# A change to a kernel

A Trainium2 kernel in Tile for eight cores. Each change is traced through the code before it is run; then its result is given, and at the end why.

## The inputs

From the reference program:

~~~python
D_MODEL = 1024
BATCH = 1
SEQ = 1024
DEPTH = 1
SSM_EXPAND = 2
SSM_D_INNER = SSM_EXPAND * D_MODEL
SSM_HEADDIM = 64
SSM_HEADS = SSM_D_INNER // SSM_HEADDIM
SSM_GROUPS = 4
SSM_HEADS_PER_GROUP = SSM_HEADS // SSM_GROUPS
SSM_STATE = 128
SSM_CONV = 4
SSM_CHUNK = 128
SSM_CONV_DIM = SSM_D_INNER + 2 * SSM_GROUPS * SSM_STATE
SSM_DT_MIN = 0.001
SSM_DT_MAX = 0.1
ATTN_HEADS = 16
ATTN_KV_HEADS = 2
ATTN_HEADDIM = 64
ATTN_GROUP = ATTN_HEADS // ATTN_KV_HEADS
WINDOW = 128
REL_BUCKETS = 32
REL_MAX_DIST = 128
D_FF = 2816
FFN_CONV = 3
DEEPNORM_ALPHA = (2.0 * DEPTH) ** 0.25
DEEPNORM_BETA = (8.0 * DEPTH) ** -0.25
LN_EPS = 1e-5
RMS_EPS = 1e-5
Z_COLS = SSM_D_INNER
XBC_COLS = SSM_CONV_DIM
DT_COLS = SSM_HEADS
Q_COLS = ATTN_HEADS * ATTN_HEADDIM
KV_COLS = ATTN_KV_HEADS * ATTN_HEADDIM
GATE_COLS = 2 * D_MODEL
IN_COLS = Z_COLS + XBC_COLS + DT_COLS + Q_COLS + 2 * KV_COLS + GATE_COLS
kernel_name = 'hybrid_ssd_swa_sink_convffn_deepnorm'
~~~

The reference program's inputs, by name, type and shape, before any split over the cores:

~~~text
x: bfloat16 [1, 1024, 1024]
rel_bias: bfloat16 [32, 16]
w_in: bfloat16 [1, 1024, 8480]
b_gate: bfloat16 [1, 2048]
ssm_conv_w: bfloat16 [1, 4, 3072]
ssm_conv_b: bfloat16 [1, 3072]
ssm_dt_bias: bfloat16 [1, 32]
ssm_a_log: bfloat16 [1, 32]
ssm_d: bfloat16 [1, 32]
ssm_norm_w: bfloat16 [1, 2048]
attn_sinks: bfloat16 [1, 16]
w_branch_ssm: bfloat16 [1, 2048, 1024]
w_branch_attn: bfloat16 [1, 1024, 1024]
w_mix_out: bfloat16 [1, 1024, 1024]
ln1_g: bfloat16 [1, 1024]
ln1_b: bfloat16 [1, 1024]
w_up: bfloat16 [1, 1024, 5632]
ffn_conv_w: bfloat16 [1, 3, 5632]
ffn_conv_b: bfloat16 [1, 5632]
w_down: bfloat16 [1, 2816, 1024]
ln2_g: bfloat16 [1, 1024]
ln2_b: bfloat16 [1, 1024]
~~~

## The kernel

This version passes the check below. Parts that the changes do not touch are left out, as marked.

~~~python
import contextlib
import math
import numpy as np
import concourse.bass as bass
from concourse import mybir
from concourse.libnrt import get_dma_mask_from_physical, logical_to_physical_core_id
BF = mybir.dt.bfloat16
F32 = mybir.dt.float32
ACT = mybir.ActivationFunctionType
ALU = mybir.AluOpType
AX = mybir.AxisListType
ds = bass.ds
ALPHA = 2.0 ** 0.25
NEG = -1.0e30
GROUPS = [list(range(8))]
def input_shard_spec():
    c8 = (None, ("core_a", "core_b", "hbm"))
    return {k: c8 for k in ("b_gate", "ssm_norm_w", "ssm_dt_bias", "ssm_a_log", "ssm_d", "attn_sinks", "rel_bias")}
def _bucket(n):
    if n < 16:
        return n
    v = np.float32(np.log(np.float32(n / 16.0))) / np.float32(math.log(128 / 16)) * np.float32(16)
    return min(31, 16 + int(v))
def kernel(tc, ins, outs):
# ... lines 25 to 28 left out
    with tc.sbuf_pool(name="const", bufs=1) as cp, \
            tc.sbuf_pool(name="big", bufs=1) as bp, \
            tc.psum_pool(name="ps", bufs=1) as pp, \
            tc.tile_pool(name="dr", bufs=1, space=bass.MemoryType.DRAM) as dp:
        KB = 4096
        ph1 = contextlib.ExitStack()
        wp = ph1.enter_context(tc.sbuf_pool(name="first", bufs=2))
        def w1(shape, dt, name):
            return wp.tile(shape, dt, name=name, bufs=1)
        def big(name, shape, off, dt=BF):
            return bp.tile(shape, dt, name=name, offset=off)
        def ps(tag, shape, dt=F32, bufs=None):
            return pp.tile(shape, dt, name=tag, tag=tag, bufs={"mm": 2, "R": 2, "tr": 1, "y": 1, "cs": 1, "sp": 1}[tag])
        def after(dma, inst):
            tc.add_manual_dep(dma.ins, inst.ins.name,
                              mybir.DependencyInfo(mybir.DependencyClass.Sync, mybir.DependencyReason.DATA))
        def mm(o, l, r, start, stop):
            return nc.tensor.matmul(o, lhsT=l, rhs=r, start=start, stop=stop, skip_group_check=True)
        xst = [big(f"xst{i}", [128, 1024], i * 2048) for i in range(8)]
        xT = big("xT", [128, 2, 8, 512], 4 * KB)
# ... lines 49 to 64 left out
        E_PE, E_DVE, E_ACT, E_SP = (mybir.EngineType.PE, mybir.EngineType.DVE, mybir.EngineType.Activation, mybir.EngineType.SP)
        region = contextlib.ExitStack()
        region.enter_context(tc.manual_schedule(engines={E_PE, E_DVE, E_ACT, E_SP}))
        ident = cp.tile([128, 128], BF, name="ident")
        cw5 = w1([128, 384], BF, "cw5")
        nc.vector.memset(cw5[:], 0.0)
        seq = cp.tile([128, 3, 32], F32, name="seq")
        nc.vector.memset(seq[:, 0, :], 1.0)
        nc.vector.memset(ident[:], 0.0)
        nc.vector.tensor_tensor_scan(out=seq[:, 1, :], data0=seq[:, 0, :], data1=seq[:, 0, :], initial=0.0, op0=ALU.mult, op1=ALU.add)
        nc.vector.transpose(out=seq[:, 2, :], in_=seq[:, 1, :])
        for g in range(0, 128, 32):
            nc.vector.tensor_tensor(out=ident[g:g + 32, g:g + 32], in0=seq[g:g + 32, 1, :], in1=seq[g:g + 32, 2, :], op=ALU.is_equal)
        lead = w1([128, 1], F32, "lead")
        nc.scalar.activation(out=lead[:], in_=cw5[:, 0:1], func=ACT.Exp)
        xr = x[0].rearrange("(t p) d -> t p d", p=128)
        for i in range(4):
            nc.sync.dma_start(out=xst[i][:], in_=xr[i])
        par = cp.tile([128, 3, 4], BF, name="par")
        pwarm = ps("cs", [128, 512])
        def warm(n):
            for _ in range(n):
                mm(pwarm[:, 0:128], ident[:], ident[:], True, True)
        for _ in range(7):
            mm(pwarm[:, 0:384], cw5[:, 0:128], cw5[:], True, True)
        pid = nc.partition_id()
        grp = pid // 2
# ... lines 92 to 94 left out
        for j, (off, n, p0) in enumerate(((pid * 256, 256, 0), (bco + 2048, 128, 256))):
            nc.gpsimd.dma_start(out=cw5[0:4, p0:p0 + n], in_=cw[0][:, ds(off, n)])
            nc.gpsimd.dma_start(out=cw5[4:5, p0:p0 + n], in_=cb_[:, ds(off, n)])
        nc.gpsimd.dma_start(out=cw5[6:7, 0:256], in_=ins["b_gate"][:, :])
        nc.gpsimd.dma_start(out=cw5[5:6, 0:256], in_=ins["ssm_norm_w"][:, :])
        rb = cp.tile([32, 2], BF, name="rb")
        nc.gpsimd.dma_start(out=rb[:], in_=ins["rel_bias"][:, :])
        sink = cp.tile([128, 2], BF, name="sink")
        nc.gpsimd.dma_start(out=sink[:], in_=ins["attn_sinks"][:, :].to_broadcast([128, 2]))
        for k in (0, 4):
            nc.sync.dma_start(out=w_xs[:, k:k + 4, :], in_=wv[:, k:k + 4, ds(pid * 256 + 2048, 256)])
        nc.sync.dma_start(out=w_bc[:], in_=wv[:, :, ds(bco + 4096, 128)])
        for j, nme in enumerate(("ssm_dt_bias", "ssm_a_log", "ssm_d")):
            nc.sync.dma_start(out=par[:, j, :], in_=ins[nme][:, :].to_broadcast([128, 4]))
        nc.sync.dma_start(out=w_dt[:], in_=wv[:, :, ds(pid * 4 + 5120, 4)])
        for i in range(4, 8):
            nc.sync.dma_start(out=xst[i][:], in_=xr[i])
        nc.sync.dma_start(out=w_q[:], in_=wv[:, :, ds(pid * 128 + 5152, 128)])
        nc.sync.dma_start(out=w_kk[:, :, 0:64], in_=wv[:, :, ds(kvh * 64 + 6176, 64)])
        nc.sync.dma_start(out=w_kk[:, :, 64:128], in_=wv[:, :, ds(kvh * 64 + 6304, 64)])
        nc.sync.dma_start(out=w_z[:], in_=wv[:, :, ds(pid * 256, 256)])
        wdma = [nc.sync.dma_start(out=w_g[:], in_=wv[:, :, ds(pid * 256 + 6432, 256)])]
        def wload(dst, src, dep=None, ahead=2):
            d = nc.sync.dma_start(out=dst, in_=src)
            after(d, wdma[-ahead] if len(wdma) >= ahead else wdma[-1])
            if dep is not None:
                after(d, dep)
            wdma.append(d)
        pcol = w1([32, 1], F32, "pcol")
        nc.gpsimd.iota(pcol[:], pattern=[[0, 1]], base=0, channel_multiplier=1, allow_small_or_imprecise_dtypes=True)
        cwT = cp.tile([128, 3, 8], F32, name="cwT")
        idx = big("idx", [32, 384], 32 * KB + 0, F32)
        gmask = big("gmask", [128, 384], 32 * KB + 1536, F32)
        gsb = big("gsb", [128, 2, 384], 32 * KB + 3072, BF)
        bias = w1([128, 2, 256], BF, "bias")
        selc = w1([128, 32], BF, "selc")
        upper = big("upper", [128, 128], 32 * KB + 5888, F32)
        lows = big("lows", [128, 128], 32 * KB + 6400, F32)
        ones = big("ones", [128, 128], 32 * KB + 6912, F32)
        ones_b = cp.tile([128, 128], BF, name="ones_b")
        hl = w1([128, 128], BF, "hl")
        nhl = w1([128, 128], BF, "nhl")
        maskc = hl
        for t, v in ((selc, 0.0), (upper, 1.0), (lows, 1.0), (ones, 1.0), (ones_b, 1.0), (nhl, 0.0), (maskc, 0.0)):
            nc.vector.memset(t[:], v)
        nc.vector.memset(pre[:, :, 0:3], 0.0)
        nc.vector.memset(idx[:], -1.0)
        nc.vector.memset(gmask[:], NEG)
        nc.vector.memset(gmask[:, 128:256], 0.0)
        for base in (0, -32):
            nc.gpsimd.affine_select(out=selc[:], in_=selc[:], compare_op=ALU.not_equal, fill=1.0, base=base,
                                    pattern=[[-1, 32]], channel_multiplier=1)
        nc.gpsimd.affine_select(out=upper[:], in_=upper[:], compare_op=ALU.is_ge, fill=0.0, base=0,
                                pattern=[[1, 128]], channel_multiplier=-1)
        nc.gpsimd.affine_select(out=lows[:], in_=lows[:], compare_op=ALU.is_gt, fill=0.0, base=0,
                                pattern=[[-1, 128]], channel_multiplier=1)
        sel = w1([128, 32, 128], BF, "sel")
        nc.gpsimd.affine_select(out=maskc[:], in_=maskc[:], compare_op=ALU.is_ge, fill=NEG, base=128,
                                pattern=[[1, 128]], channel_multiplier=-2)
        for base in (128, 127):
            nc.gpsimd.affine_select(out=nhl[:], in_=nhl[:], compare_op=ALU.not_equal, fill=1.0, base=base,
                                    pattern=[[1, 128]], channel_multiplier=-2)
        nc.gpsimd.tensor_copy(out=sel[0:64], in_=selc[0:64].unsqueeze(2).to_broadcast([64, 32, 128]))
        def bucket_index():
            u = 128
            while u < 256:
                bkt = _bucket(255 - u)
                e = u
                while e < 256 and _bucket(255 - e) == bkt:
                    e += 1
                nc.vector.memset(idx[:, u:e], float(bkt))
                u = e
        region.close()
        region = contextlib.ExitStack()
        region.enter_context(tc.manual_schedule(engines={E_PE, E_DVE, E_ACT}))
        def proj(w, c0, half, done, dep=None):
            p = ps("mm", [128, 512])
            for k in range(8):
                m = mm(p[:], w[:, k, c0:c0 + 128], xT[:, half, k, :], k == 0, k == 7)
                kept_mm[0] = m
                if dep is not None:
                    after(m, kept[dep])
                if k == 7:
                    done(p)
                yield
        kept_mm = [None]
        kept_act = [None]
        conv_src = ((w_xs, 0), (w_xs, 128), (w_bc, 0))
        conv_dst = (xsT[:, 0, :], xsT[:, 1, :], bcm[:])
        def pre_proj(b, half):
            def done(p):
                if b == 1:
                    nc.vector.tensor_copy(out=pre[:, b, 3 + half * 512:3 + (half + 1) * 512], in_=p[:])
                else:
                    nc.scalar.copy(out=pre[:, b, 3 + half * 512:3 + (half + 1) * 512], in_=p[:])
            return proj(conv_src[b][0], conv_src[b][1], half, done)
        def conv(b, half, tag="mm", late=None):
            hs = slice(half * 512, (half + 1) * 512)
            pc = ps(tag, [128, 512])
            for j in range(4):
                mm(pc[:], diag[:, b * 4 + j, :], pre[:, b, half * 512 + j:half * 512 + j + 512], j == 0, j == 3)
                if j == 3:
                    th = wp.tile([128, 512], BF, name="th")
                    ch = wp.tile([128, 512], BF, name="ch")
                    nc.scalar.activation(out=th[:], in_=pc[:], func=ACT.Tanh, bias=cwT[:, b, 4:5], scale=1.0)
                    nc.scalar.activation(out=ch[:], in_=pc[:], func=ACT.Identity, bias=cwT[:, b, 4:5], scale=1.0)
                    def end():
                        return nc.vector.scalar_tensor_tensor(out=conv_dst[b][:, hs], in0=th[:], scalar=1.0, in1=ch[:], op0=ALU.add, op1=ALU.mult)
                    if late is None:
                        end()
# ... lines 205 to 207 left out
        def proj_q(half, late=None):
            hs = slice(half * 512, (half + 1) * 512)
            def done(p):
                def end():
                    nc.vector.tensor_scalar(out=qz[0:64, 0, hs], in0=p[0:64, :], scalar1=0.125, scalar2=None, op0=ALU.mult)
                    nc.vector.tensor_scalar(out=qz[64:128, 1, hs], in0=p[64:128, :], scalar1=0.125, scalar2=None, op0=ALU.mult)
                if late is None:
                    end()
                else:
                    late.append(end)
            return proj(w_q, 0, half, done)
        def proj_z(b, half):
            hs = slice(half * 512, (half + 1) * 512)
            def done(p):
                th = wp.tile([128, 512], BF, name="th")
                nc.scalar.activation(out=th[:], in_=p[:], func=ACT.Tanh, scale=0.5)
                nc.vector.scalar_tensor_tensor(out=zT[:, b, hs], in0=th[:], scalar=1.0, in1=p[:], op0=ALU.add, op1=ALU.mult)
            return proj(w_z, b * 128, half, done)
        def proj_g(b, half):
            def done(p):
                th = wp.tile([128, 512], BF, name="th")
                kept_act[0] = nc.scalar.activation(out=th[:], in_=p[:], func=ACT.Tanh, bias=cwT[:, b, 6:7], scale=0.5)
                nc.vector.tensor_scalar(out=gsend[:, half * 4:(half + 1) * 4, b * 128:(b + 1) * 128],
                                        in0=th[:].rearrange("p (c t) -> p c t", t=128), scalar1=0.5, scalar2=0.5, op0=ALU.mult, op1=ALU.add)
            return proj(w_g, b * 128, half, done)
        def run(g):
            for _ in g:
                pass
        def swap_bc(half):
            hs = slice(half * 512, (half + 1) * 512)
            with tc.collective(replica_groups=GROUPS, shared_outs=[bc[:, :, hs]], sems=1, stream=f"bc{half}") as cc:
                for arm in tc.SwitchCoreId([mybir.EngineType.Pool], n=128):
                    me = arm.logical % 8
                    tr, total = [], 0
                    for r in (me - me % 2, me - me % 2 + 1):
                        phys = logical_to_physical_core_id(arm.logical - me + r)
                        mask = get_dma_mask_from_physical(arm.pa.phys, phys)
                        half_mask = sum(1 << e for e in [e for e in range(16) if mask >> e & 1][(r % 2)::2])
                        tr.append(bass.RemoteDMATransfer(src=bcm[:, hs], dst=bass.Dst(bc[:, me % 2, hs], rid=arm.pa.rid, pnc=phys % 8, write_sem=cc.sems[0].sem),
                                                         dma_engine_mask=half_mask))
                        back = get_dma_mask_from_physical(phys, arm.pa.phys)
                        total += len([e for e in range(16) if back >> e & 1][(me % 2)::2])
                    cc.remote_dma_fused(tr)
                    cc.wait_inc(cc.sems[0], total, acquire=[bc[:, :, hs]])
        def transpose_x(i):
            pa, pb = ps("R", [128, 5, 128], BF), ps(("tr", "y")[i % 2], [128, 3, 128], BF)
            for k in range(8):
                nc.tensor.transpose(pa[:, k, :] if k < 5 else pb[:, k - 5, :], xst[i][:, k * 128:(k + 1) * 128], ident[:])
            nc.vector.tensor_copy(out=xT[:, i // 4, 0:5, i % 4 * 128:i % 4 * 128 + 128], in_=pa[:])
            nc.scalar.copy(out=xT[:, i // 4, 5:8, i % 4 * 128:i % 4 * 128 + 128], in_=pb[:])
        dt = cp.tile([128, 8, 4], F32, name="dt")
        parf = cp.tile([128, 3, 4], F32, name="parf")
        kvown = w1([128, 256], BF, "kvown")
        vown = big("vown", [128, 2, 192], 32 * KB + 7424)
        q0 = (pid % 4) // 2 * 4096 + (pid % 2) * 256
        xTf = xT[:].rearrange("p h k t -> p (h k t)")
        def proj_kv():
            p = ps("y", [128, 256])
            for k in range(8):
                mm(p[:], w_kk[:, k, :], xTf[:, ds(q0 + k * 512, 256)], k == 0, k == 7)
            nc.vector.tensor_copy(out=kvown[:], in_=p[:])
        def turn_v():
            p = ps("sp", [128, 2, 128], BF)
            for c in range(2):
                nc.tensor.transpose(p[:, c, :], kvown[:, c * 128:(c + 1) * 128], ident[:])
            nc.vector.tensor_copy(out=vown[:, :, 64:128], in_=p[:, :, 64:128])
        def swap_kv():
            with tc.collective(replica_groups=GROUPS, shared_outs=[kk[:], vz[:]], sems=1, stream="kv") as cc:
                for arm in tc.SwitchCoreId([mybir.EngineType.Pool], n=128):
                    me = arm.logical % 8
                    tr, total = [], 0
                    for r in range(me - me % 4, me - me % 4 + 4):
                        phys = logical_to_physical_core_id(arm.logical - me + r)
                        mask = get_dma_mask_from_physical(arm.pa.phys, phys)
                        engines = [e for e in range(16) if mask >> e & 1]
                        a, b = me % 4 * 256, me % 4 * 2
                        for t, (src, dst) in enumerate(((kvown[0:64], kk[0:64, a:a + 256]), (kvown[0:64], kk[64:128, a:a + 256]),
                                                            (vown[:], vz[:, b:b + 2, :]))):
                            tr.append(bass.RemoteDMATransfer(src=src, dst=bass.Dst(dst, rid=arm.pa.rid, pnc=phys % 8, write_sem=cc.sems[0].sem),
                                                             dma_engine_mask=sum(1 << e for e in engines[4 * (r % 4) + t:4 * (r % 4) + (t + 1, 4)[t == 2]])))
                        back = get_dma_mask_from_physical(phys, arm.pa.phys)
                        engines = [e for e in range(16) if back >> e & 1]
                        total += len(engines[4 * (me % 4):4 * (me % 4) + 4])
                    cc.remote_dma_fused(tr)
                    cc.wait_inc(cc.sems[0], total, acquire=[kk[:], vz[:]])
        def proj_dt():
            p = ps("tr", [128, 8, 4])
            for c in range(8):
                for k in range(8):
                    mm(p[:, c, :], xT[:, c // 4, k, c % 4 * 128:c % 4 * 128 + 128], w_dt[:, k, :], k == 0, k == 7)
            nc.vector.tensor_tensor(out=dt[:], in0=p[:], in1=parf[:, 0, :].unsqueeze(1).to_broadcast([128, 8, 4]), op=ALU.add)
        transpose_x(0)
        transpose_x(1)
        transpose_x(2)
        transpose_x(3)
        warm(4)
        xdp = [w1([128, 2, 256], BF, f"xdp{i}") for i in range(2)]
        hp = [w1([128, 2, 256], BF, f"hp{i}") for i in range(3)]
        av = w1([128, 4], F32, "av")
        nc.scalar.activation(out=av[:], in_=par[:, 1, :], func=ACT.Exp)
        bucket_index()
        nc.vector.tensor_copy(out=parf[:], in_=par[:])
        nc.vector.memset(vown[:], 0.0)
        adt = w1([128, 128], F32, "adt")
        nc.vector.memset(adt[:], 0.0)
        for t in xdp + hp:
            nc.vector.memset(t[:], 0.0)
        nc.gpsimd.memset(qz[:], 0.0)
        nc.vector.tensor_copy(out=sel[64:128], in_=maskc[64:128].unsqueeze(1).to_broadcast([64, 32, 128]))
        run(pre_proj(0, 0))
        run(pre_proj(1, 0))
        run(pre_proj(2, 0))
        transpose_x(4)
        transpose_x(5)
        pcw = ps("sp", [128, 3, 128], BF)
        for b in range(3):
            nc.tensor.transpose(pcw[:, b, :], cw5[:, b * 128:(b + 1) * 128], ident[:])
        nc.vector.tensor_scalar(out=cwT[:], in0=pcw[:, :, 0:8], scalar1=0.5, scalar2=None, op0=ALU.mult)
        nc.vector.tensor_copy(out=cwT[:, :, 5:6], in_=pcw[:, :, 5:6])
        def make_diag(b):
            for j in range(4):
                nc.vector.tensor_scalar(out=diag[:, b * 4 + j, :], in0=ident[:], scalar1=cwT[:, b, j:j + 1], scalar2=None, op0=ALU.mult)
        make_diag(2)
        make_diag(0)
        rbb = big("rbb", [32, 2, 128], 32 * KB + 5376, BF)
        nc.vector.tensor_copy(out=rbb[:], in_=rb[:].unsqueeze(2).to_broadcast([32, 2, 128]))
        oneh = big("oneh", [32, 384], 32 * KB + 4608, BF)
        nc.vector.tensor_scalar(out=oneh[:], in0=idx[:], scalar1=pcol[:], scalar2=None, op0=ALU.is_equal)
        qlate = []
        run(proj_q(0, qlate))
        late = []
        run(conv(2, 0, "mm", late))
        transpose_x(6)
        transpose_x(7)
        late[0]()
        swap_bc(0)
        nc.scalar.activation(out=lead[:], in_=lead[:], func=ACT.Softplus)
        scr = dp.tile([2, 49152], BF, name="scr")
        for h in range(2):
            pg = ps(("cs", "sp")[h], [128, 384])
            mm(pg[:], rbb[:, h, :], oneh[:], True, True)
            nc.vector.tensor_tensor(out=gsb[:, h, :], in0=pg[:], in1=gmask[:], op=ALU.add)
            nc.sync.dma_start(out=scr[h, :].rearrange("(q j) -> q j", j=384), in_=gsb[:, h, :])
        for h in range(2):
            bias_in = nc.sync.dma_start(out=bias[:, h, :], in_=scr[h, 127:127 + 383 * 128].rearrange("(q j) -> q j", j=383)[:, 0:256])
        qlate[0]()
        proj_dt()
        dtf = dt[:].rearrange("p c h -> p (c h)")
        nc.scalar.activation(out=dtf, in_=dtf, func=ACT.Softplus)
        proj_kv()
        late = []
        run(conv(0, 0, "R", late))
        for k in range(2):
            nc.vector.scalar_tensor_tensor(out=adt[:, k * 32:(k + 1) * 32].rearrange("p (c h) -> p c h", h=4), in0=dt[:], scalar=-1.0,
                                           in1=av[:].unsqueeze(1).to_broadcast([128, 8, 4]), op0=ALU.mult, op1=ALU.mult)
        turn_v()
        swap_kv()
        make_diag(1)
        pa = ps("cs", [128, 192])
        mm(pa[:, 0:128], adt[:], upper[:], True, True)
        mm(pa[:, 128:160], lows[:], adt[:, 0:32], True, True)
        mm(pa[:, 160:192], ones[:], adt[:, 0:32], True, True)
        nc.vector.tensor_copy(out=hl[:], in_=pa[:, 0:128])
        nc.vector.tensor_tensor(out=hl[32:64, :], in0=pa[32:64, 0:128], in1=hl[32:64, :], op=ALU.subtract)
        nc.vector.tensor_scalar(out=nhl[0:64], in0=hl[0:64], scalar1=-1.0, scalar2=None, op0=ALU.mult)
        dend = cp.tile([128, 8, 4], F32, name="dend")
        cdec = cp.tile([128, 8, 4], F32, name="cdec")
        nc.scalar.activation(out=dend[:].rearrange("p c h -> p (c h)"), in_=pa[:, 128:160], func=ACT.Exp)
        nc.scalar.activation(out=cdec[:].rearrange("p c h -> p (c h)"), in_=pa[:, 160:192], func=ACT.Exp)
        gate = late[0]()
        nc.vector.tensor_tensor(out=dend[:], in0=dend[:], in1=dt[:], op=ALU.mult)
        run(conv(1, 0, "R"))
        sinkf = cp.tile([128, 2], F32, name="sinkf")
        nsink = cp.tile([128, 2], F32, name="nsink")
        nc.vector.tensor_copy(out=sinkf[:], in_=sink[:])
        nc.vector.tensor_scalar(out=nsink[:], in0=sinkf[:], scalar1=-1.0, scalar2=None, op0=ALU.mult)
        lneg = [w1([128, 2, 256], F32, f"lneg{i}") for i in range(2)]
        for t in lneg:
            nc.vector.tensor_copy(out=t[:, :, 0:1], in_=nsink[:].unsqueeze(2))
        dD = w1([128, 2, 128], BF, "dD")
        for h in range(4):
            c0 = (h % 2) * 64
            nc.vector.tensor_scalar(out=dD[:, h // 2, c0:c0 + 64], in0=ident[:, c0:c0 + 64],
                                    scalar1=parf[:, 2, h:h + 1], scalar2=None, op0=ALU.mult)
        ysend = w1([128, 8, 129], F32, "ysend")
        yrecv = cp.tile([128, 8, 129], F32, name="yrecv")
        ysb, yrb = ysend[:].bitcast(BF), yrecv[:].bitcast(BF)
        asend = w1([128, 8, 128], BF, "asend")
        arecv = cp.tile([128, 8, 128], BF, name="arecv")
        gsend = w1([128, 8, 256], BF, "gsend")
        grecv = cp.tile([128, 8, 256], BF, name="grecv")
        hst = w1([128, 4, 64], F32, "hst")
        def pad4(t):
            return t[:].rearrange("p b (h c) -> p (b h) c", c=128)[:, :, 0:64]
        at = {}
        def a1(i):
            lo = 0 if i else 128
            L = ps("R", [128, 2, 256])
# ... lines 406 to 408 left out
            st = wp.tile([128, 8], F32, name="st_a")
            Ls = lneg[i % 2]
            for h in range(2):
                nc.vector.tensor_tensor_reduce(out=Ls[:, h, j:], in0=L[:, h, j:], in1=bias[:, h, j:], scale=-1.0, scalar=nsink[:, h:h + 1],
                                               op0=ALU.add, op1=ALU.min, accum_out=st[:, h:h + 1])
            if i == 0:
                nc.vector.tensor_tensor(out=st[:, 2:4], in0=st[:, 0:2], in1=sinkf[:], op=ALU.add)
            P = wp.tile([128, 2, 256], BF, name="P")
            for h in range(2):
                nc.scalar.activation(out=P[:, h, lo:], in_=Ls[:, h, lo:], func=ACT.Exp, bias=st[:, h:h + 1], scale=-1.0,
                                     accum_out=st[:, 4 + h:5 + h])
            if i == 0:
                nc.scalar.activation(out=st[:, 2:4], in_=st[:, 2:4], func=ACT.Exp)
            else:
                nc.gpsimd.memset(P[:, :, 0:1], 0.0)
            at[i] = (st, P, lo)
        def a1b(i):
            st, P, lo = at[i]
            if i == 0:
                nc.vector.tensor_tensor(out=st[:, 4:6], in0=st[:, 4:6], in1=st[:, 2:4], op=ALU.add)
            nc.vector.reciprocal(out=st[:, 6:8], in_=st[:, 4:6])
            for h in range(2):
                nc.vector.tensor_scalar(out=P[:, h, lo:], in0=P[:, h, lo:], scalar1=st[:, 6 + h:7 + h], scalar2=None, op0=ALU.mult)
        def a2(i):
            st, P, lo = at[i]
            pt = ps("tr", [128, 4, 128], BF)
            for h in range(2):
                for s in range(lo // 128, 2):
                    nc.tensor.transpose(pt[:, s * 2 + h, :], P[:, h, s * 128:(s + 1) * 128], ident[:])
            PT = wp.tile([128, 4, 128], BF, name="PT")
            s0 = (lo // 128) * 2
            nc.scalar.copy(out=PT[:, s0:, :], in_=pt[:, s0:, :])
            at[i] = (PT, lo)
        def a3(i):
            PT, lo = at[i]
            ks = range(lo // 128, 2)
            oT = ps("y", [128, 128])
            n = 0
            tot = 2 * len(ks)
            for s in ks:
                for h in range(2):
                    blk = i - 1 + s
                    mm(oT[:], vz[:, blk, 64 - h * 64:192 - h * 64], PT[:, s * 2 + h, :], n == 0, n == tot - 1)
                    n += 1
            nc.scalar.copy(out=asend[:, i, :], in_=oT[:])
        pcs = ps("cs", [128, 512])
        kept = {}
        def cols(c):
            return slice(c * 128, (c + 1) * 128)
        def s1(c):
            R = ps("R", [128, 4, 128])
            for h in range(4):
                mm(R[:, h, :], sel[:, c * 4 + h, :], hl[:], h == 0, False)
            E = None
            if c:
                E = wp.tile([128, 4, 128], BF, name="E")
                nc.scalar.activation(out=E[:], in_=R[:], func=ACT.Exp)
            kept[c] = [R, E]
        def s1b(c):
            R, E = kept[c]
            mm(R[:], nhl[:], sel[:, c * 4:(c + 1) * 4, :], False, True)
            M = wp.tile([128, 4, 128], BF, name="M")
            nc.scalar.activation(out=M[:], in_=R[:], func=ACT.Exp)
            nc.gpsimd.affine_select(out=M[:], in_=M[:], compare_op=ALU.is_ge, fill=0.0, base=0,
                                    pattern=[[0, 4], [1, 128]], channel_multiplier=-1)
            if c:
                nc.gpsimd.tensor_tensor(out=E[:], in0=E[:], in1=bc[:, 1, cols(c)].unsqueeze(1).to_broadcast([128, 4, 128]), op=ALU.mult)
            kept[c].append(M)
        def s2(c):
            cs = cols(c)
            pt = ps("sp", [128, 3, 128], BF)
            tb = nc.tensor.transpose(pt[:, 2, :], bc[:, 0, cs], ident[:])
            if c == 0:
                after(tb, kept_mm[0])
            mm(pcs[:, 0:128], bc[:, 0, cs], bc[:, 1, cs], True, True)
            for b in range(2):
                nc.tensor.transpose(pt[:, b, :], xsT[:, b, cs], ident[:])
            bs = None
            if c < 7:
                bs = wp.tile([128, 128], BF, name="bs")
                nc.scalar.copy(out=bs[:], in_=pt[:, 2, :])
            cbs = wp.tile([128, 128], BF, name="cbs")
            nc.scalar.copy(out=cbs[:], in_=pcs[:, 0:128])
            xv = pt[:, 0:2, :].rearrange("p b (h c) -> p (b h) c", c=64)
            xe = None
            if c < 7:
                xe = wp.tile([128, 4, 64], BF, name="xe")
                nc.vector.tensor_tensor(out=xe[:], in0=xv, in1=dend[:, c, :].unsqueeze(2).to_broadcast([128, 4, 64]), op=ALU.mult)
            nc.vector.tensor_tensor(out=pad4(xdp[c % 2]), in0=xv, in1=dt[:, c, :].unsqueeze(2).to_broadcast([128, 4, 64]), op=ALU.mult)
            kept[c] += [bs, cbs, xe]
        def s2b(c):
            M, cbs = kept[c][2], kept[c][4]
            nc.vector.tensor_tensor(out=M[:], in0=M[:], in1=cbs[:].unsqueeze(1).to_broadcast([128, 4, 128]), op=ALU.mult)
        def s3(c):
            if c == 7:
                return
            bs, xe = kept[c][3], kept[c][5]
            stp = pcs[:, 128:384].rearrange("p (h c) -> p h c", c=64)
            mm(stp, bs[:], xe[:], True, True)
            if c == 0:
                nc.vector.tensor_copy(out=hst[:], in_=stp)
            else:
                nc.gpsimd.tensor_tensor(out=hst[:], in0=hst[:], in1=cdec[:, c, :].unsqueeze(2).to_broadcast([128, 4, 64]), op=ALU.mult)
                nc.vector.tensor_tensor(out=hst[:], in0=hst[:], in1=stp, op=ALU.add)
            nc.gpsimd.tensor_copy(out=pad4(hp[(c + 1) % 3]), in_=hst[:])
        def s4(c):
            cs = cols(c)
            E, M, xd = kept[c][1], kept[c][2], xdp[c % 2]
            yp = ps("y", [128, 2, 128])
            hv = hp[c % 3]
            for b in range(2):
                mm(yp[:, b, :], dD[:, b, :], xsT[:, b, cs], b == 0, False)
                for h in range(2):
                    kept['last', c] = mm(yp[:, b, :], xd[:, b, h * 64:h * 64 + 128], M[:, b * 2 + h, :], False, c == 0 and h == 1)
                if c:
                    for h in range(2):
                        mm(yp[:, b, :], hv[:, b, h * 64:h * 64 + 128], E[:, b * 2 + h, :], False, h == 1)
            yz = wp.tile([128, 2, 128], BF, name="yz")
            nc.vector.scalar_tensor_tensor(out=yz[:], in0=yp[:], scalar=0.5, in1=zT[:, :, cs], op0=ALU.mult, op1=ALU.mult)
            sq = wp.tile([128, 2, 128], BF, name="sq")
            nc.vector.tensor_tensor(out=sq[:], in0=yz[:], in1=yz[:], op=ALU.mult)
            for b in range(2):
                if b and c < 6:
                    nc.scalar.activation(out=ysb[:, c, 128:256], in_=yz[:, 1, :], func=ACT.Copy, scale=cwT[:, 1, 5:6])
                    continue
                (nc.gpsimd if c < 6 else nc.vector).tensor_scalar(out=ysb[:, c, b * 128:(b + 1) * 128], in0=yz[:, b, :], scalar1=cwT[:, b, 5:6], scalar2=None, op0=ALU.mult)
            kept[c] = sq
        def s5(c):
            sq = kept[c]
            for b in range(2):
                mm(pcs[:, 384 + c:385 + c], sq[:, b, :], ones_b[:, 0:1], b == 0, b == 1)
            nc.vector.tensor_copy(out=ysend[:, c, 128:129], in_=pcs[:, 384 + c:385 + c])
        def all_to_all(dst, src, stream):
            with tc.collective(replica_groups=GROUPS, shared_outs=[dst[:]], sems=1, stream=stream) as cc:
                cc.remote_dma_broadcast_einops(dst[:], src[:], remote_sem=cc.sems[0], rearrange="R P S F -> S P R F")
                cc.wait_inc(cc.sems[0], 16, acquire=[dst[:]])
# ... lines 545 to 550 left out
        xres = cp.tile([128, 1024], BF, name="xres")
# ... lines 552 to 557 left out
        after(nc.sync.dma_start(out=xres[:], in_=x[0, ds(pid * 128, 128), :]), gate)
# ... lines 559 to 561 left out
        def load_up(j, dep=None):
            t = big(f"wu{j}", [128, 8, 256], wu_slots[j] * KB)
            c0 = (j // 2) * 256 + (j % 2) * 2816
            wload(t[:], wuv[:, :, c0:c0 + 256], dep, 3 if dep is not None else 2)
            wu.append(t)
# ... lines 567 to 579 left out
        queue = fill_pieces()
        def fill(n):
            for _ in range(n):
                next(queue, None)
# ... lines 584 to 592 left out
        s3(0)
        fill(4)
        a2(0)
        a1(1)
        fill(6)
        a3(0)
        fills = ((3, 3, 3, 3), (3, 3, 3, 3), (3, 3, 3, 3), (2, 2, 2, 2), (2, 2, 2, 2), (2, 2, 2, 2), (2, 2, 2, 2), (2, 2, 2, 0))
        for k in range(8):
            f = fills[k]
            if k < 7:
                s1(k + 1)
                a1b(k + 1)
            fill(f[0])
            if k:
                s5(k - 1)
            if k < 7:
                s1b(k + 1)
                a2(k + 1)
            fill(f[1])
            if k < 7:
                s2(k + 1)
            if k < 6:
                a1(k + 2)
            fill(f[2])
            if k < 7:
                a3(k + 1)
# ... lines 619 to 621 left out
                s3(k + 1)
            fill(f[3])
            s4(k)
        fill(2)
        s5(7)
        all_to_all(yrecv, ysend, "ssm")
        fill(100)
        for j in range(9):
            load_up(j)
        lnb = {}
        for nme in ("ln1_g", "ln1_b", "ln2_g", "ln2_b"):
            lnb[nme] = cp.tile([128, 1024], BF, name=nme)
            after(nc.sync.dma_start(out=lnb[nme][:], in_=ins[nme][:, :].to_broadcast([128, 1024])), gate)
        ph1.close()
        ph2 = contextlib.ExitStack()
        wp = ph2.enter_context(tc.sbuf_pool(name="second", bufs=2, reuse_waits="tile"))
        fr = cp.tile([128, 2, 128], BF, name="fr")
        nc.gpsimd.memset(fr[:], 0.0)
        fcw, fcb = ins["ffn_conv_w"], ins["ffn_conv_b"]
        rows = lambda ap: ap.rearrange("(b c) -> b c", c=128)
# ... lines 642 to 647 left out
        fw = cp.tile([128, 2, 96], F32, name="fw")
        pf = ps("tr", [128, 2, 128], BF)
        for i in range(2):
            nc.tensor.transpose(pf[:, i, :], fr[:, i, :], ident[:])
        nc.vector.tensor_copy(out=fw[:], in_=pf[:, :, 0:96])
        dg = wp.tile([128, 11, 3, 128], BF, name="dg", bufs=1)
        eps = cp.tile([128, 1], F32, name="eps")
        nc.gpsimd.memset(eps[:], 1e-5)
        def rsqrt(ap, scale):
            nc.scalar.activation(out=ap, in_=ap, func=ACT.Ln, scale=scale, bias=eps[:])
            return nc.scalar.activation(out=ap, in_=ap, func=ACT.Exp, scale=-0.5)
        after(nc.scalar.preload_act_table_set("natural_log_exp_and_others"), kept_act[0])
        manual = contextlib.ExitStack()
# ... lines 661 to 664 left out
        def residual(n, tag, w, src):
            p = ps(tag, [128, w])
            if tag == "sp":
                mm(p[:], ident[:], xres[:, 0:w], True, True)
            nc.scalar.mul(out=p[:], in_=src, mul=ALPHA)
            return p[:]
        def mix_residual(n):
            pmx[n] = residual(n, ("mm", "mm", "y", "sp")[n], cuts[n].stop - cuts[n].start, xres[:, cuts[n]])
        pat = [ps("mm", [128, 4, 128]) for _ in range(2)]
        for n in range(2):
            for q in range(4):
                c0 = (n * 4 + q) * 128
                if n == 1 and q == 2:
                    rg = cp.tile([128, 4], F32, name="rg")
                    ssv = yrecv[:, :, 128:129].rearrange("p r o -> p (r o)").rearrange("p (g two) -> p g two", two=2)
                    got = nc.vector.tensor_tensor(out=rg[:], in0=ssv[:, :, 0], in1=ssv[:, :, 1], op=ALU.add)
                    for j in range(9, 20):
                        load_up(j, got)
                    rsqrt(rg[:], 1.0 / 512)
                    all_to_all(grecv, gsend, "gates")
                    dgr = wp.tile([128, 4, 128], BF, name="dgr", bufs=1)
                    mix_residual(2)
                    mix_residual(3)
                    rrow = wp.tile([128, 4, 128], BF, name="rrow", bufs=1)
                    for g in range(4):
                        nc.vector.tensor_scalar(out=dgr[:, g, :], in0=ident[:], scalar1=rg[:, g:g + 1], scalar2=None, op0=ALU.mult)
                        prr = ps(("tr", "cs", "R", "R")[g], [128, 128])
                        mm(prr[:], ones_b[:], dgr[:, g, :], True, True)
                        nc.scalar.copy(out=rrow[:, g, :], in_=prr[:])
                for k in range(8):
                    mm(pat[n][:, q, :], wba[:, k, c0:c0 + 128], arecv[:, k, :], k == 0 and q == 0, k == 7)
        ysc = wp.tile([128, 8, 2, 128], BF, name="ysc", tag="yA", bufs=1)
        for g in range(4):
            last_ysc = nc.vector.tensor_tensor(out=ysc[:, 2 * g:2 * g + 2], in0=yrb[:, 2 * g:2 * g + 2, 0:256].rearrange("p r (b t) -> p r b t", t=128),
                                    in1=rrow[:, g, :].unsqueeze(1).unsqueeze(1).to_broadcast([128, 2, 2, 128]), op=ALU.mult)
        for j in range(11):
            for t in range(3):
                c = (t % 2) * 44 + 2 * j + 1
                after(nc.vector.tensor_scalar(out=dg[:, j, t, :], in0=ident[:], scalar1=fw[:, t // 2, c:c + 1], scalar2=None, op0=ALU.mult), last_ysc)
        pss = [ps("R", [128, 4, 128]) for _ in range(2)]
        mT = wp.tile([128, 8, 128], BF, name="mT", bufs=1)
        for n in range(2):
# ... lines 707 to 709 left out
            ma = wp.tile([128, 4, 128], BF, name="ma")
# ... lines 711 to 717 left out
            ms = wp.tile([128, 4, 128], BF, name="ms")
            nc.vector.tensor_tensor(out=ms[:], in0=pss[n][:], in1=gs[:, ns, :], op=ALU.mult)
            nc.vector.tensor_tensor(out=mT[:, ns, :], in0=ms[:], in1=ma[:], op=ALU.add)
        def layer_stats(bst):
            mv = wp.tile([128, 4], F32, name="mv")
            nc.vector.bn_aggr(out=mv[:, 0:2], in_=bst[:])
            nc.scalar.activation(out=mv[:, 2:3], in_=mv[:, 1:2], func=ACT.Ln, scale=1.0, bias=eps[:])
            mv_rs = nc.scalar.activation(out=mv[:, 2:3], in_=mv[:, 2:3], func=ACT.Exp, scale=-0.5)
            return mv, mv_rs
        bst = wp.tile([128, 4, 6], F32, name="bst")
# ... lines 728 to 730 left out
        for half in range(2):
            for n, ns in enumerate(cuts):
                for k in range(half * 4, half * 4 + 4):
                    mm(pmx[n], mT[:, k, :], wmx[:, k, ns], False, k == 7)
        for n, ns in enumerate(cuts):
            nc.vector.bn_stats(out=bst[:, n, :], in_=pmx[n])
        def keep_warm(n, tag):
            p = ps(tag, [128, 512])
            for _ in range(n):
                mm(p[:], ident[:], xres[:, 0:512], True, True)
        keep_warm(7, "tr")
        mv, mv_rs = layer_stats(bst)
        xn = wp.tile([128, 1024], BF, name="xn", tag="b2", bufs=1)
        nc.vector.scalar_tensor_tensor(out=mv[:, 3:4], in0=mv[:, 0:1], scalar=-1.0, in1=mv[:, 2:3], op0=ALU.mult, op1=ALU.mult)
        def norm(n, a, b):
            o, p = xn[:, cuts[n].start + a:cuts[n].start + b], pmx[n][:, a:b]
            if n % 2:
                nc.scalar.activation(out=o, in_=p, func=ACT.Identity, scale=mv[:, 2:3], bias=mv[:, 3:4])
            else:
                nc.vector.tensor_scalar(out=o, in0=p, scalar1=mv[:, 0:1], scalar2=mv[:, 2:3], op0=ALU.subtract, op1=ALU.mult)
        h1T = wp.tile([128, 8, 130], BF, name="h1T", bufs=1)
        pus = [{}, {}]
        def turn(tag, ks):
            pt = ps(tag, [128, len(ks), 128], BF)
            for i, k in enumerate(ks):
                nc.tensor.transpose(pt[:, i, :], xn[:, k * 128:(k + 1) * 128], ident[:])
            return pt
        def affine(pt, ks, act):
            for i, k in enumerate(ks):
                sc, bi = fw[:, 0, 88 + k:89 + k], fw[:, 1, 88 + k:89 + k]
                if act:
                    ins_ = nc.scalar.activation(out=h1T[:, k, 2:130], in_=pt[:, i, :], func=ACT.Identity, scale=sc, bias=bi)
                else:
                    ins_ = nc.vector.tensor_scalar(out=h1T[:, k, 2:130], in0=pt[:, i, :], scalar1=sc, scalar2=bi, op0=ALU.mult, op1=ALU.add)
            return ins_
        def up_by_k(ks):
            for k in ks:
                for j in range(2):
                    for v in range(2):
                        if k == 0:
                            pus[j][v] = ps(("R", "mm")[v], [128, 2, 130])
                        for b in range(2):
                            mm(pus[j][v][:, b, 2:130], wu[2 * j + v][:, k, b * 128:(b + 1) * 128], h1T[:, k, 2:130], k == 0 and b == 0, k == 7)
# ... lines 774 to 788 left out
        hsend = cp.tile([128, 16], BF, name="hsend")
        hrecv = cp.tile([128, 9, 16], BF, name="hrecv")
        nc.gpsimd.memset(hrecv[:, 0, :], 0.0)
        nc.vector.tensor_copy(out=hsend[:].rearrange("p (k t) -> p k t", t=2), in_=h1T[:, :, 128:130])
        h1a = wp.tile([128, 1024], F32, name="h1a", tag="fA", bufs=1)
# ... lines 794 to 812 left out
        aT = wp.tile([128, 22, 128], BF, name="aT", tag="yA", bufs=1)
        def up(j, pus, c0=0):
            for v in range(2):
                pu = ps(("R", "mm", "R", "mm", "tr", "cs")[(2 * j + v) % 6], [128, 2, 130])
                pus[v] = pu
                for b in range(2):
                    for k in range(8):
                        w = wu[2 * j + v][:, k, b * 128:(b + 1) * 128]
                        mm(pu[:, b, c0:], w, h1T[:, k, c0:], k == 0 and b == 0, k == 7)
        def up_halo(j, pus):
            for v in range(2):
                for b in range(2):
                    for k in range(8):
                        mm(pus[v][:, b, 0:2], wu[2 * j + v][:, k, b * 128:(b + 1) * 128], h1T[:, k, 0:2], k == 0, k == 7)
        st8 = {}
        def conv_a(j, pus):
            cv = wp.tile([128, 3, 128], F32, name="cv", bufs=3)
            ue = wp.tile([128, 130], BF, name="ue")
# ... lines 831 to 841 left out
        def conv_b(j):
            cv, ue = st8[j]
            pc = ps(("y", "sp")[j % 2], [128, 128])
            for t in range(3):
                mm(pc[:], dg[:, j, t, :], ue[:, t:t + 128], t == 0, t == 2)
            sg = wp.tile([128, 2, 128], F32, name="sg")
            nc.scalar.activation(out=sg[:, 0, :], in_=cv[:, 0, :], func=ACT.Silu)
            blk = 2 * j + 1
            kept_act[0] = nc.scalar.activation(out=sg[:, 1, :], in_=pc[:], func=ACT.Silu, bias=fw[:, 1, 44 + blk:45 + blk], scale=1.0)
            a = (nc.gpsimd if j < 9 else nc.vector).tensor_tensor(out=aT[:, 2 * j:2 * j + 2, :], in0=cv[:, 1:3, :], in1=sg[:], op=ALU.mult)
            if j in (2, 3, 4, 5):
                after(nc.gpsimd.memset(fall[j - 2][:].bitcast(F32), 0.0), a)
# ... lines 854 to 874 left out
        r2 = wp.tile([128, 1024], F32, name="r2", tag="fB", bufs=1)
        bst = wp.tile([128, 4, 6], F32, name="bst")
        def down(n, kbs):
            for kb in kbs:
                mm(pd[n], aT[:, kb, :], wd[kb // 2][:, kb % 2, n * 256:(n + 1) * 256], False, kb == 21)
# ... lines 880 to 889 left out
        fin = [wp.tile([128, 256], BF, name=f"fin{n}", bufs=1) for n in range(4)]
# ... lines 891 to 916 left out
~~~

## The check

Each version is built for the chip and then run in the instruction-level simulator with its race detector on. The run must end, and the outputs must be finite and agree with the reference within bounds. A version can fail by a data race, a semaphore race, a deadlock, NaN or inf, wrong values, a read of memory that it has not written, or a refusal by the build. The simulator fills memory that was never written with NaN and refuses most reads of bytes that still belong to an earlier tile. Tile gives a tile its slot at its first write; tiles of one tag take their slots in the order in which the code first writes them, while other ready work may be reordered; a deadlock over slots is found when the kernel is built.

## Change 1, to the kernel above

~~~diff
--- before.py
+++ after.py
@@ -132,10 +132,9 @@
         lows = big("lows", [128, 128], 32 * KB + 6400, F32)
         ones = big("ones", [128, 128], 32 * KB + 6912, F32)
         ones_b = cp.tile([128, 128], BF, name="ones_b")
-        hl = w1([128, 128], BF, "hl")
-        nhl = w1([128, 128], BF, "nhl")
-        maskc = hl
-        for t, v in ((selc, 0.0), (upper, 1.0), (lows, 1.0), (ones, 1.0), (ones_b, 1.0), (nhl, 0.0), (maskc, 0.0)):
+        hl = w1([64, 128], BF, "hl")
+        ncum = w1([128, 32], F32, "ncum")
+        for t, v in ((selc, 0.0), (upper, 1.0), (lows, 1.0), (ones, 1.0), (ones_b, 1.0)):
             nc.vector.memset(t[:], v)
         nc.vector.memset(pre[:, :, 0:3], 0.0)
         nc.vector.memset(idx[:], -1.0)
@@ -148,13 +147,8 @@
                                 pattern=[[1, 128]], channel_multiplier=-1)
         nc.gpsimd.affine_select(out=lows[:], in_=lows[:], compare_op=ALU.is_gt, fill=0.0, base=0,
                                 pattern=[[-1, 128]], channel_multiplier=1)
-        sel = w1([128, 32, 128], BF, "sel")
-        nc.gpsimd.affine_select(out=maskc[:], in_=maskc[:], compare_op=ALU.is_ge, fill=NEG, base=128,
-                                pattern=[[1, 128]], channel_multiplier=-2)
-        for base in (128, 127):
-            nc.gpsimd.affine_select(out=nhl[:], in_=nhl[:], compare_op=ALU.not_equal, fill=1.0, base=base,
-                                    pattern=[[1, 128]], channel_multiplier=-2)
-        nc.gpsimd.tensor_copy(out=sel[0:64], in_=selc[0:64].unsqueeze(2).to_broadcast([64, 32, 128]))
+        sel = w1([64, 32, 128], BF, "sel")
+        nc.gpsimd.tensor_copy(out=sel[:], in_=selc[0:64].unsqueeze(2).to_broadcast([64, 32, 128]))
         def bucket_index():
             u = 128
             while u < 256:
@@ -313,7 +307,6 @@
         for t in xdp + hp:
             nc.vector.memset(t[:], 0.0)
         nc.gpsimd.memset(qz[:], 0.0)
-        nc.vector.tensor_copy(out=sel[64:128], in_=maskc[64:128].unsqueeze(1).to_broadcast([64, 32, 128]))
         run(pre_proj(0, 0))
         run(pre_proj(1, 0))
         run(pre_proj(2, 0))
@@ -363,13 +356,14 @@
         turn_v()
         swap_kv()
         make_diag(1)
-        pa = ps("cs", [128, 192])
+        pa = ps("cs", [128, 224])
         mm(pa[:, 0:128], adt[:], upper[:], True, True)
         mm(pa[:, 128:160], lows[:], adt[:, 0:32], True, True)
         mm(pa[:, 160:192], ones[:], adt[:, 0:32], True, True)
-        nc.vector.tensor_copy(out=hl[:], in_=pa[:, 0:128])
+        mm(pa[:, 192:224], upper[:], adt[:, 0:32], True, True)
+        nc.vector.tensor_copy(out=hl[:], in_=pa[0:64, 0:128])
         nc.vector.tensor_tensor(out=hl[32:64, :], in0=pa[32:64, 0:128], in1=hl[32:64, :], op=ALU.subtract)
-        nc.vector.tensor_scalar(out=nhl[0:64], in0=hl[0:64], scalar1=-1.0, scalar2=None, op0=ALU.mult)
+        nc.vector.tensor_scalar(out=ncum[:], in0=pa[:, 192:224], scalar1=-1.0, scalar2=None, op0=ALU.mult)
         dend = cp.tile([128, 8, 4], F32, name="dend")
         cdec = cp.tile([128, 8, 4], F32, name="cdec")
         nc.scalar.activation(out=dend[:].rearrange("p c h -> p (c h)"), in_=pa[:, 128:160], func=ACT.Exp)
@@ -458,7 +452,7 @@
         def s1(c):
             R = ps("R", [128, 4, 128])
             for h in range(4):
-                mm(R[:, h, :], sel[:, c * 4 + h, :], hl[:], h == 0, False)
+                mm(R[:, h, :], sel[:, c * 4 + h, :], hl[:], h == 0, h == 3)
             E = None
             if c:
                 E = wp.tile([128, 4, 128], BF, name="E")
@@ -466,9 +460,9 @@
             kept[c] = [R, E]
         def s1b(c):
             R, E = kept[c]
-            mm(R[:], nhl[:], sel[:, c * 4:(c + 1) * 4, :], False, True)
             M = wp.tile([128, 4, 128], BF, name="M")
-            nc.scalar.activation(out=M[:], in_=R[:], func=ACT.Exp)
+            for h in range(4):
+                nc.scalar.activation(out=M[:, h, :], in_=R[:, h, :], func=ACT.Exp, bias=ncum[:, c * 4 + h:c * 4 + h + 1], scale=1.0)
             nc.gpsimd.affine_select(out=M[:], in_=M[:], compare_op=ALU.is_ge, fill=0.0, base=0,
                                     pattern=[[0, 4], [1, 128]], channel_multiplier=-1)
             if c:
~~~

### Trace

1. The hunks in order.
 - Setup: `hl` shrinks from [128,128] to [64,128]; `nhl` and `maskc` go, with their memsets; `ncum` [128,32] F32 is new in pool `first`.
 - Selectors: `sel` becomes [64,32,128]; three Pool `affine_select` calls are removed; the Pool copy now fills all of `sel`.
 - The DVE copy of `maskc[64:128]` into `sel[64:128]` is removed.
 - `pa`, tag "cs", grows from 192 to 224 columns; a fourth matmul writes 192:224; `hl` is copied from partitions 0:64 only; `ncum` replaces the `nhl` negation.
 - `s1`: stop is now set at h == 3.
 - `s1b`: the `nhl` matmul is removed; one Exp over R becomes four, each with a `bias=ncum[...]` column.

2. `pa`: 224 fp32 are 896 bytes, inside a 2 KiB bank. Do four `start=True` matmuls in one bank harm each other? Each is a complete group on its own columns. By the Trainium skill's PSUM page, a starting matmul clears written-bits over the bank, not data, and none of these groups adds again afterwards. The earlier columns survive.

3. Does `mm(pa[:, 192:224], upper[:], adt[:, 0:32], True, True)` give the right sum? `upper[k,m]` is 1 where m - k >= 0. The output at partition m is the sum of adt[k] for k <= m, the cumulative sum at position m for column c*4+h. The first matmul gives the same sum laid out as [column, t]. `upper` and `adt` already feed other matmuls here in F32, so the operand pairing is legal. `ncum` is then minus the cumulative sum, one value per partition.

4. `hl` and `sel` at K = 64. `adt` columns 0:32 and 32:64 both hold the decay. `hl[0:32]` is its bf16 high part and `hl[32:64]` the residue from `pa[32:64, 0:128]` minus `hl[32:64, :]`. `selc` has ones at p = column and at p = 32 + column, so for c = 0, h = 0 rows 0 and 32 are picked, and for c = 7, h = 3 rows 31 and 63. The former rows 64:128 of `hl` came from zero columns of `adt`, so in `s1` they added zero. R still equals cum at t, as high plus low. Both `sel[c*4+h]` [64,128] and `hl` [64,128] contract over 64 partitions.

5. Is any byte of `hl`, `sel` or `ncum` read before it is written? `hl` lost its memset through `maskc`, but `tensor_copy(out=hl[:], in_=pa[0:64, 0:128])` fills all 64 rows before the subtraction. `sel[:]` is filled wholly by the Pool copy from `selc[0:64]`. `ncum[:]` is filled by DVE in the same block, before any `s1b`. Tile orders these across engines. No printed line still names `nhl` or `maskc`.

6. R in PSUM. In `s1`, h = 0 clears the bank and h = 1, 2, 3 meet clear bits, so they overwrite. The four Exp reads cover columns 0:128 through 384:512 of R. The PE no longer writes R after the E read, which removes a dependency and adds none. "R" keeps two slots, taken in the same order as before.

7. Operands of the new activation: `ncum[:, c*4+h : +1]` is a [128,1] F32 pointer in SBUF, legal as bias. For c = 7, h = 3 the index is 31, the last column. Scale is 1.0. The output `M[:, h, :]` covers all of M over four trips. `ncum` tensor_scalar has one PSUM input starting at partition 0, so no two-input quadrant case arises. Space does not grow: `nhl` took 256 bytes per partition and `ncum` takes 128.

8. Accuracy on the kept half. Formerly the same bf16 pair was added and subtracted, cancelling on the diagonal. Now the high-low pair is set against F32 `ncum`. With |cum| near 200 the pair's error is about 200 * 2^-17, roughly 0.0015, below bf16 rounding of M. This does not give wrong values.

9. What did the removed rows do? `maskc` held NEG at row 64+j where 128 + t - 2p < 0, that is t < 2j. `nhl` at that row had ones at columns s = 2j and 2j+1. The removed matmul therefore added -1e30 to R[s,t] for every t < 2*(s//2), before Exp. Only entries such as t = s-1 with odd s were left for the later `affine_select`. For s = 127 the mask covered t = 0..125.

10. After the change, what does Exp see at s = 127, t = 0? The argument is cum_0 - cum_127. `adt` is -dt * exp(a_log), so cum falls with t, and the argument is the positive sum of dt*A over 127 steps. fp32 exp overflows above about 88.7, so a mean dt*A above 0.70 gives inf. The constants name dt between 0.001 and 0.1, and the projection through Softplus spreads it further. With dt 0.1, A need only exceed 7. The values of `ssm_a_log` are not printed; if A spans the customary 1 to 16, several of the 32 heads exceed the limit. The ScalarE page says nothing that clamps an Exp result; it states only that +Inf input gives +Inf.

11. Does a line remove the inf? `affine_select(out=M[:], in_=M[:], compare_op=ALU.is_ge, fill=0.0, ...)` replaces every t < s by 0.0 before E, `s2b` or `s4` use M. If it selects, rather than multiplies, final outputs stay finite. But the inf has by then been written by ScalarE into M and read by Pool. A check for non-finite values on the way meets it at the activation, first at `s1b(0)`. Whether this simulator tests intermediate writes cannot be settled from the code; the removed coarse mask, which leaves only neighbours unmasked and is otherwise redundant with the select, has the purpose of keeping this Exp finite.

12. Weighing. Layout, initialisation, slots, bank flags and operand rules close. The one open fault is the unmasked Exp in `s1b`, whose argument at t < s is positive and grows with 127 steps of decay. It depends on input magnitude and on the finite test of intermediates, not on schedule. The forecast is that inf appears in M; should inputs be mild, or only outputs be tested, the later select closes it and the version passes.

Verdict before the run: it produces NaN or inf (chance of passing: 40 in 100).

### Result

The version produced NaN or inf.

~~~text
concourse.bass_interp.WorkerFailure: Worker process crashed during simulation: 1 (exit code 1), 3 (exit code 1), 4 (exit code 1), 8 (exit code 1)
Worker 1 raised bass_rust.NonfiniteError: dt.float32@R_1160_set:[[512, 128], [1, 128]]_acted has 83 nonfinite elements, 0.506591796875%
(The other workers' errors are in this exception's `raised`, and on stderr.)
~~~

## Trying a fix

Step 10 found it. The message counts 83 nonfinite elements, 0.5066% of the 128 by 128 values of one head's `R[:, h, :]` inside the activation; row step 512 is R's four heads. Workers 1, 3, 4 and 8 crashed; only worker 1's error is printed. The argument needs a ceiling before Exp.

~~~diff
--- before.py
+++ after.py
@@ -462,6 +462,8 @@
             R, E = kept[c]
             M = wp.tile([128, 4, 128], BF, name="M")
+            nc.vector.scalar_tensor_tensor(out=R[:], in0=R[:], scalar=-1.0, in1=ncum[:, c * 4:(c + 1) * 4].unsqueeze(2).to_broadcast([128, 4, 128]),
+                                           op0=ALU.mult, op1=ALU.max)
             for h in range(4):
-                nc.scalar.activation(out=M[:, h, :], in_=R[:, h, :], func=ACT.Exp, bias=ncum[:, c * 4 + h:c * 4 + h + 1], scale=1.0)
+                nc.scalar.activation(out=M[:, h, :], in_=R[:, h, :], func=ACT.Exp, bias=ncum[:, c * 4 + h:c * 4 + h + 1], scale=-1.0)
             nc.gpsimd.affine_select(out=M[:], in_=M[:], compare_op=ALU.is_ge, fill=0.0, base=0,
                                     pattern=[[0, 4], [1, 128]], channel_multiplier=-1)
~~~

R becomes max(-R, `ncum`), so Exp with scale -1.0 and bias `ncum` sees min(R - cum, 0) and stays at or below 1. On the kept half the difference is already nonpositive apart from rounding, so values hold. The F32 PSUM write follows E's read, which Tile orders, and takes no space. Remaining risks are the extra DVE instruction and a tolerance failure that the crash hid; both look small. Chance of passing: 88 in 100.

The patched version passed the check.

The run confirms that the cap on the Exp argument removes the nonfinite values and that the outputs stay within bounds; the patched version was not run on a chip. The patch cures the fault. The removal of the `nhl` matmul, the 64-row `sel` and `hl` and the four biased activations all stay. It gives up one thing: the first Exp of `M` now waits for a VectorE pass over R, which holds the "R" slot through that pass.

## Why change 1 failed

The deciding rules are the code's arithmetic and, from the message, that the simulator tests an activation's result for finiteness, although the later `affine_select` on `M` replaces those entries. Before the change, `mm(R[:], nhl[:], sel[:, c * 4:(c + 1) * 4, :], False, True)` kept the argument low: through `maskc` it added NEG for t < 2*(s//2) ahead of Exp.

On a chip the printed code has `affine_select` overwrite every t < s entry of `M` with 0.0 before `s2b` or `s4` reads it, so only the checker objects (not run).

The trace in hindsight. Steps 9 and 10 decided it. Recounted: 88.7/127 is 0.70; for s = 127 the old mask covered t = 0..125; 896 bytes, 128 against 256 bytes and 200 * 2^-17 = 0.0015 all hold. One clause of step 10 is false: besides +Inf, the Trainium skill's page "ScalarE: Activation LUTs" gives Exp's results for NaN and -Inf and says that the profile stage clamps out-of-range inputs to ±max; the message's nonfinite result does not rest on that clause. Step 10 guessed at `ssm_a_log`, whose values are not printed; the result confirms arguments large enough. Step 11 names `E` among the users of `M`, which is false: `E` is multiplied by `bc` and never reads `M`; only `s2b` and `s4` use it after the select. Step 11's open doubt is settled: the intermediate activation result is tested. Its "first at `s1b(0)`" stays unconfirmed, since the message gives no chunk. The pass of the patched version, which kept the rest of the change, bears out steps 2 to 8 on layout, initialisation, bank flags and accuracy as far as the check reaches, and shows no second fault behind the first.

To carry over. When a mask is moved from before an Exp to after it, work out the largest argument at the entries the mask used to cover: a later select repairs the values used, but this simulator already tests the Exp result for finiteness.
